# A change to a kernel

A Trainium2 kernel in raw Bass. Each change is traced through the code before it is run; then its result is given, and at the end why.

## The inputs

From the reference program:

~~~python
D_MODEL = 1024
BATCH = 1
SEQ = 512
DEPTH = 2
HEAD_DIM = 64
N_Q_HEADS = 8
N_KV_HEADS = 2
GQA_GROUP = N_Q_HEADS // N_KV_HEADS
WINDOW = 128
ROPE_THETA = 10000.0
RET_HEADS = 4
RET_QK_DIM = 128
RET_V_DIM = 2 * RET_QK_DIM
RET_CHUNK = 128
RET_THETA = 10000.0
D_FF = 4 * D_MODEL
EPS = 1e-6
ATT_Q = N_Q_HEADS * HEAD_DIM
ATT_KV = N_KV_HEADS * HEAD_DIM
RET_QK = RET_HEADS * RET_QK_DIM
RET_V = RET_HEADS * RET_V_DIM
SPLIT_SIZES = (ATT_Q, ATT_KV, ATT_KV, RET_QK, RET_QK, RET_V, RET_V, D_MODEL, D_MODEL)
W_IN = sum(SPLIT_SIZES)
SPLIT_POINTS = tuple(int(v) for v in np.cumsum(SPLIT_SIZES)[:-1])
CHUNK = 64
Q_BLOCK = 128
ATT_HEADS = 8
ATT_HEAD_DIM = 64
IDX_HEADS = 8
IDX_DIM = 64
TOPK_MAX = 256
ROPE_THETA_2 = 500000.0
ROPE_FRACTION_DIV = 4
GLA_HEADS = 4
GLA_DK = 128
GLA_DV = 256
GLA_GATE_RANK = 16
GLA_TAU = 16.0
D_FF_2 = 2816
CONV_WIDTH = 3
LN_EPS = 1e-5
DN_ALPHA = (2.0 * DEPTH) ** 0.25
DN_BETA = (8.0 * DEPTH) ** -0.25
IDXQ_WIDTH = IDX_HEADS * IDX_DIM
def setup_inputs(seed=0):
    out = dict(first_inputs(seed))
    for name, value in second_inputs(seed + 1).items():
        if name != "x":
            out[name + "_2"] = value
    return out
def setup_inputs(seed=0):
    import zlib
    import numpy as np
    out = dict(_drawn_inputs(seed))
    spreads = {}
    factors = {'sinks': 6.766,
     'gla_b_gate_2': 4.4,
     'gla_norm_g_2': 8.0,
     'b_mix_out_2': 2.699,
     'conv_b_2': 6.002}
    for name, (base, spread) in spreads.items():
        noise = np.random.default_rng([zlib.crc32(name.encode()), seed]).standard_normal(out[name].shape)
        drawn = base * np.exp(spread * noise) if base else spread * noise
        out[name] = __import__('jax').numpy.asarray(drawn.astype(out[name].dtype))
    for name, factor in factors.items():
        out[name] = (out[name] * factor).astype(out[name].dtype)
    return out
~~~

## The kernel

This version passes the check below. Parts that the changes do not touch are left out, as marked.

~~~python
from contextlib import ExitStack
import numpy as np
import concourse.bass as bass
from concourse import mybir
F32 = mybir.dt.float32
F32R = mybir.dt.float32r
I32 = mybir.dt.int32
ALU = mybir.AluOpType
ACT = mybir.ActivationFunctionType
AX = mybir.AxisListType.X
P = 128
D = 1024
S = 512
DEPTH = 2
KD = D // P
NB = S // P
EPS = 1e-6
LN_EPS = 1e-5
NEG = -1.0e30
TAKEN = -3.0e38
PANEL = 2048
HD = 64
WINDOW = 128
RET_HEADS, RET_QK, RET_V = 4, 128, 256
D_FF = 4 * D
FF1_GROUPS = 8
TOPK = min(256, S // 4)
GLA_HEADS, GLA_DK, GLA_DV, GLA_RANK, GLA_TAU = 4, 128, 256, 16, 16.0
D_FF2 = 2816
FF2_GROUPS = D_FF2 // (2 * P)
DN_ALPHA = (2.0 * DEPTH) ** 0.25
ROPE_ORDER = np.r_[0:16, 32:48, 16:32, 48:64]
NPA = 33 + 4 * FF1_GROUPS
# ... lines 34 to 39 stand in the diff
def _cols(w, n=256):
    return [_panel(w[:, c:c + n]) for c in range(0, w.shape[1], n)]
def _stream(i):
    out = []
    for l in range(DEPTH):
        w = i["w_in"][l]
        q, k, v, rq, rk, rv, rg, ga, gb = np.split(w, [512, 640, 768, 1280, 1792, 2816, 3840, 4864], axis=1)
        q = q.reshape(D, 2, 4, HD).transpose(0, 2, 1, 3)[..., ROPE_ORDER].reshape(D, 512)
        k = k.reshape(D, 2, HD)[..., ROPE_ORDER].reshape(D, 128)
        wa = i["w_a"][l].reshape(2, 4, HD, D).transpose(1, 0, 2, 3).reshape(512, D)
        qp = _cols(q)
        out += [qp[0], _panel(np.concatenate([k, v], 1)), qp[1]] + _cols(rq) + _cols(rk) + _cols(ga)
        rvp, rgp = _cols(rv), _cols(rg)
        out += [rvp[0]] + _cols(wa, 512) + [rgp[0]]
        for h in range(1, RET_HEADS):
            out += [rvp[h], rgp[h]]
        out += _cols(gb) + _cols(i["w_b"][l]) + _cols(i["w_out"][l])
        up = _cols(i["w_up"][l])
        down = [p for g in range(FF1_GROUPS) for p in _cols(i["w_down"][l][g * 512:(g + 1) * 512], 512)]
        out += up[0:2]
        for g in range(FF1_GROUPS):
            out += up[2 * g + 2:2 * g + 4] + down[2 * g:2 * g + 2]
    for l in range(DEPTH):
        w = i["w_in_2"][l]
        aq, ak, av, iq, ik, iw, gq, gk, gv, glr, gr, ga, gb = np.split(
            w, [512, 1024, 1536, 2048, 2112, 2120, 2632, 3144, 4168, 4184, 5208, 6232], axis=1)
        z = np.zeros((D, 1), np.float32)
        misc = _panel(np.concatenate([ik, glr, np.repeat(z, 16, 1), iw, np.repeat(z, 24, 1)], axis=1))
        out += _cols(iq) + [np.concatenate([misc, np.zeros((P, PANEL // 2), np.float32)], axis=1)] + _cols(aq) + _cols(ak) + _cols(av) + _cols(ga)
        gkp = _cols(gk)
# ... lines 70 to 88 left out
VA = dict(g_mix=0, g_mlp=8, sinks=16)
VB = dict(gla_g=0, b_mix=8, ln1_g=16, ln1_b=24, ln2_g=32, ln2_b=40, conv_b=48, conv_w=92, g_final=224)
VW = 232
def _vectors(i):
    out = np.zeros((2 * DEPTH, P, VW), np.float32)
    for l in range(DEPTH):
        a, b = out[l], out[DEPTH + l]
# ... lines 96 to 106 left out
CA = dict(ident=0, ones=128, decay=512, xi=1024, zeta=1536, mask=1540)
CB = dict(ident=0, ones=128, later=384, total=512, inv=514)
# ... lines 109 to 147 left out
class Steps:
    def __init__(self, eng, name, sem, marks, sems):
        self.eng, self.name, self.sem, self.marks, self.sems = eng, name, sem, marks, sems
        self.n = 0
    def after(self, *names, own=True):
        need = {}
        for name in names:
            if name is None or (name not in self.marks and not self.marks.get("complete")):
                continue
            who, n = self.marks[name]
            need[who] = max(need.get(who, 0), n)
        if own:
            need[self.name] = self.n
        for who, n in need.items():
            if n > 0:
                self.eng.wait_ge(self.sems[who], n)
    def done(self, instruction, *name):
        instruction.then_inc(self.sem, 1)
        self.n += 1
        if name:
            self.marks[name if len(name) > 1 else name[0]] = (self.name, self.n)
def program(nc, stream, x_in, consts_in, rot_in, vec_in, wgate_in, pos_in, out, marks):
    ctx = ExitStack()
    with ctx:
        def sb(name, shape, dt=F32):
            return ctx.enter_context(nc.sbuf_tensor(name, shape, dt))
        def sem(name):
            return ctx.enter_context(nc.semaphore(name))
        X = sb("x", [P, KD, S])
        XH, XL = sb("x_hi", [P, KD, S], F32R), sb("x_lo", [P, KD, S], F32R)
        with nc.sbuf_tensor("scratch", [P, 2 * KD, S], F32) as scratch:
            YSCR = scratch
        YH, YL = sb("y_hi", [P, KD, S], F32R), sb("y_lo", [P, KD, S], F32R)
        WH, WL = sb("w_hi", [P, 2, PANEL], F32R), sb("w_lo", [P, 2, PANEL], F32R)
        RAW = sb("w_raw", [P, 2, PANEL])
        with nc.sbuf_tensor("arena", [P, 28, S], F32) as arena:
            AR = arena
        sb("arena_lower", [P, 12, S])
        OWN_H, OWN_L = {}, {}
        for p in range(2):
            OWN_H[p], OWN_L[p] = sb("own_hi%d" % p, [P, PANEL], F32R), sb("own_lo%d" % p, [P, PANEL], F32R)
        TMP = sb("tmp", [P, 4, S])
        CT = sb("ct", [P, CW])
        ROT = sb("rotary", [P, 2, S])
        VEC = sb("vec", [P, 2, VW])
        ST = sb("stats", [P, 108])
        WG = sb("w_gate", [P, S])
        PS = ctx.enter_context(nc.psum_tensor("ps", [P, 8, S], F32))
        raw_full = [sem("raw_full0"), sem("raw_full1")]
        hi_ready, lo_ready = sem("hi_ready"), sem("lo_ready")
# ... lines 198 to 204 stand in the diff
        conv_begun, tap_added, gelu_done = sem("conv_begun"), sem("tap_added"), sem("gelu_done")
        block = ctx.enter_context(nc.Block())
        def unit(a, n=1):
            return AR[:, a:a + n, :]
        G = unit(20, 8)
        SB = unit(0, 8)
        n_consts = [0]
        def const_dma(eng, dst, src, name):
            if n_consts[0]:
                eng.wait_ge(const_loaded, 16 * n_consts[0])
            eng.dma_start(dst, src).then_inc(const_loaded, 16)
            n_consts[0] += 1
            marks[name] = ("const", 16 * n_consts[0])
        def at_a(l):
            n = NPA * l
            return dict(q=n, kv=n + 1, rq=n + 3, rk=n + 5, ga=n + 7, rv0=n + 11, wa=n + 12, rv=n + 13, gb=n + 21, wb=n + 25,
                        wo=n + 29, ff=n + 33)
        def at_b(l):
            n = DEPTH * NPA + NPB * l
            return dict(iq=n, misc=n + 2, q=n + 3, k=n + 5, v=n + 7, ga=n + 9, gq=n + 13, gk=n + 15, wa=n + 17,
                        gv=n + 19, gb=n + 27, wb=n + 31, wo=n + 35, ff=n + 39)
        own_place = {at(l)["ff"] + p: p for at in (at_a, at_b) for l in range(DEPTH) for p in range(2)}
        own_place.update({at_b(l)["ff"] + 3 * FF2_GROUPS - 2 + p: p for l in range(DEPTH) for p in range(2)})
        own_place.update({at_b(l)["iq" if l == 0 else "misc"] + p: p for l in range(DEPTH) for p in range(2)})
        def columns_used(c):
            return PANEL // 2 if c == at_b(1)["misc"] else PANEL
        def high(c):
            return OWN_H[own_place[c]] if c in own_place else WH[:, c % 2, :]
        def low(c):
            return OWN_L[own_place[c]] if c in own_place else WL[:, c % 2, :]
        @block.sync
        def _(sp):
            for c in range(4):
                k = slice(2 * c, 2 * c + 2)
                sp.dma_start(X[:, k, :], x_in.rearrange("(k p) s -> p k s", p=P)[:, k, :]).then_inc(x_loaded[c], 16)
                marks[("x_in", c)] = ("x%d" % c, 16)
            sp.wait_ge(x_loaded[2], 16)
            with sp.Fori(0, NPANELS // 2) as i:
                for s in range(2):
                    sp.wait_ge(lo_ready, 2 * i + s + 1)
                    sp.dma_start(RAW[:, s, :], stream[bass.ds(2 * i + s, 1), :, :].rearrange("o p n -> p (o n)"))\
                        .then_inc(raw_full[s], 16)
            for k in range(KD):
                sp.wait_ge(sems["act"], marks.get(("b", DEPTH - 1, "ln2_x", k), ("act", 1))[1])
                sp.dma_start(out.rearrange("(k p) s -> p k s", p=P)[:, k, :], X[:, k, :]).then_inc(stored, 16)
            sp.wait_ge(stored, 16 * KD)
        @block.gpsimd
        def _(pool):
            pool.sem_inc(lo_ready, 2)
            def low_half(first, i, j):
                c = first + j
                for o in range(0, columns_used(c), S):
                    if o % (2 * S) == 0:
                        pool.wait_ge(hi_ready, 4 * i + 2 * c + o // (2 * S) + 1)
                    ins = nc.gpsimd.tensor_tensor(low(c)[:, o:o + S], RAW[:, c % 2, o:o + S], high(c)[:, o:o + S].bitcast(F32),
                                                  ALU.subtract)
                ins.then_inc(lo_ready, 1)
            first = 0
            for end in sorted(c for c, p in own_place.items() if p == 0) + [NPANELS]:
                if end > first:
                    with pool.Fori(0, (end - first) // 2) as i:
                        low_half(first, i, 0)
                        low_half(first, i, 1)
# ... lines 268 to 273 stand in the diff
            g1, g2 = FF1_GROUPS * DEPTH, FF2_GROUPS * l
            return 4 * (g1 + g2), 8 * (g1 + g2), 4 * g1 + 2 * g2
        def tiles_b(i):
            return ((8, 9), (10, 11), (12,), (0, 1), (2, 3), (4, 5), (6, 7))[i]
        def columns_b(j):
            return slice(P, S) if 8 <= j < 12 else slice(0, S)
        def dots_behind(j):
            return ((), (), (0, 1), (2, 3), (4, 5), (6, 7), (8, 9), (10, 11))[j]
        def mask_b(b):
            if b == 3:
                return YSCR[:, KD, :]
            o = 18 * S + (0, 128, 384)[b]
            return AR[:, :, :].rearrange("p a s -> p (a s)")[:, o:o + (b + 1) * P]
        def pairs_a(l):
            out = []
            for i in range(16):
                n, j = i // 4, i % 4
                k0, nk = max(n - 1, 0), min(n + 1, 2)
                out.append(dict(nk=nk * P, part=n, q=AR[:, j, n * P:(n + 1) * P], k=AR[:, 4, k0 * P:(k0 + nk) * P],
                                v=lambda kb, k0=k0: AR[:, 5, (k0 + kb) * P:(k0 + kb + 1) * P],
                                mask=CT[:, 1796 - nk * P:1796], sink=2 * j,
                                ready=[("a", l, "v_read"), ("a", l, "roped", 4)],
                                o=lambda m, n=n, j=j: AR[:, 14 + j:14 + j + m, n * P:(n + 1) * P]))
            return out
        def pairs_b(l):
            out = []
            for i in range(16):
                b, j = i // 4, i % 4
                out.append(dict(nk=(b + 1) * P, part=b, q=AR[:, j, b * P:(b + 1) * P], k=AR[:, 4 + j, 0:(b + 1) * P],
                                v=lambda kb, j=j: AR[:, 14 + kb, 2 * j * 64:(2 * j + 2) * 64],
# ... lines 304 to 307 left out
        def dots_kept(i, nk):
            return TMP[:, 2 * (i % 2):2 * (i % 2) + 2, 0:nk]
        def probs(i, nk):
            return YSCR[:, KD + 2:KD + 4, 0:nk] if i % 3 == 2 else TMP[:, 2 * (i % 3):2 * (i % 3) + 2, 0:nk]
# ... lines 312 to 335 left out
        def next_rot(l, t):
            return {("a", DEPTH - 1): 0}.get((t, l), l + 1 if t == "b" and l + 1 < DEPTH else None)
# ... lines 338 to 341 left out
        def bank_of(*name):
            return PS[:, marks.get(("bank",) + name, 0), :]
# ... lines 344 to 360 left out
        def _(pe):
            T = Steps(pe, "pe", sems["pe"], marks, sems)
# ... lines 363 to 420 left out
            def gemm_two(n, banks, ready, high_ready, name, columns):
                for p in range(2):
                    pe.wait_ge(lo_ready, n + p + 3)
                for j, b in enumerate(banks):
# ... lines 425 to 427 left out
                for k in range(KD):
                    T.after(high_ready(k), own=False)
                    for j, b in enumerate(banks):
# ... lines 431 to 433 left out
                    for j, b in enumerate(banks):
# ... lines 435 to 489 left out
            def offset_sum(t, l, which, bank, ready):
                T.after(ready, bank_reader[bank], own=False)
                mm = pe.matmul(PS[:, bank, :], CT[:, 128:256], X[:, 0, :], start=True, stop=True)
                T.done(mm, t, l, which + "_c")
                bank_reader[bank] = (t, l, which + "_shifted", KD - 1)
            def layer_sums(t, l, which, bank):
# ... lines 496 to 501 left out
                token_columns(TMP[:, 1, :], bank + 3, P, False, False)
                T.after((t, l, which + "_sum"), bank_reader[bank + 1], own=False)
                T.done(token_columns(TMP[:, 2, :], bank + 1, OWN_COLUMNS), t, l, which + "_tokens")
                T.after((t, l, which + "_sq", KD - 1), own=False)
                T.done(token_columns(square_of(which, KD - 1), bank + 3, P, False), t, l, which + "_ms")
                spread(bank + 2, (t, l, which + "_minus_mean"), (t, l, which + "_mean"), 0)
                bank_reader[bank + 1] = (t, l, which + "_token_ms")
                bank_reader[bank + 2] = (t, l, which + "_centered", KD - 1)
# ... lines 510 to 519 left out
            def inverse_deviation(bank, t, l, which):
                T.after((t, l, which + "_acc", KD - 2), bank_reader[bank], own=False)
                token_columns(TMP[:, 2, :], bank, P, True, False)
                T.after((t, l, which + "_sq", KD - 1), own=False)
                T.done(token_columns(TMP[:, (KD - 1) % 2, :], bank, P, False), t, l, which + "_ms")
# ... lines 525 to 529 left out
            def attention(pairs, l, t, fillers):
# ... lines 531 to 533 left out
                def scores(i):
                    nk = steps[i][0]["nk"]
                    for u, U in enumerate(steps[i]):
# ... lines 537 to 549 left out
                def outputs(i):
                    n = steps[i][0]["nk"] // P
                    T.after((t, l, "pt_read", i), (t, l, "o_read", i - 1) if i else bank_reader[2], own=False)
                    for u, U in enumerate(steps[i]):
# ... lines 554 to 585 left out
            def mixer_gemms(l, w, t, gates):
                ring[0] = 4
                for i, _ in enumerate(gates):
# ... lines 589 to 606 left out
            def ffn(l, t, ff, groups, kt, base_t, base_d, base_h, h_ready, behind_panel=None, behind_tile=None):
# ... lines 608 to 610 left out
                def first_up():
# ... lines 612 to 623 left out
                    offset_sum(t, l, "ln2", 4, (t, l, "x2_scaled", 0))
# ... lines 625 to 744 left out
            for l in range(DEPTH):
# ... lines 746 to 788 left out
                for h in range(RET_HEADS):
# ... lines 790 to 804 left out
                    for c in range(NB - 1):
                        mm = pe.matmul(PS[:, 6 + c // 2, (c % 2) * 256:(c % 2) * 256 + 256], TMP[:, 1, c * P:(c + 1) * P],
# ... lines 807 to 810 left out
                    for e in range(2):
                        for c in range(NB):
                            ps = PS[:, 4 + e, c * P:(c + 1) * P]
                            mm = pe.matmul(ps, v[:, c, e * P:(e + 1) * P], TMP[:, 0, c * P:(c + 1) * P],
                                           start=True, stop=(c == 0))
                            if c:
                                o = 4 * S + (c - 1) * 256 + e * P
                                mm = pe.matmul(ps, AR[:, o // S, o % S:o % S + P], TMP[:, 2, c * P:(c + 1) * P],
# ... lines 819 to 826 left out
                def sums_of_squares():
                    token_sums(TMP[:, 2, :], 6, (t, l, "n2_acc", KD - 1), (t, l, "n2_ms"))
# ... lines 829 to 834 left out
            for l in range(DEPTH):
# ... lines 836 to 919 left out
                def variance(h):
                    column_sums(lambda e: TMP[:, 0, :], 1, 3, lambda e: (t, l, "o_sq_sum", h),
# ... lines 922 to 961 left out
                for which in ("ln1", "ln2"):
                    if which == "ln2":
# ... lines 964 to 966 left out
                    if (which, l) != ("ln2", DEPTH - 1):
                        keep_clock(bank + 1, 2)
        @block.scalar
        def _(act):
            A = Steps(act, "act", sems["act"], marks, sems)
            def hi(c, k=0, i=0, used=None):
# ... lines 973 to 981 left out
                for o in range(0, columns_used(c), 2 * S):
                    act.activation(wh[:, o:o + 2 * S], RAW[:, s, o:o + 2 * S], ACT.Copy)\
                       .then_inc(hi_ready, PANEL // columns_used(c))
            def panel_used(c):
                who, n = marks.get(("panel", c), ("pe", 1))
                return sems[who], n
# ... lines 988 to 991 left out
            def read(name, dst, func=ACT.Copy, *after, **kw):
                A.after(name, *after)
                A.done(act.activation(dst, bank_of(*name), func, **kw), *(("read",) + name))
            def split_hi(dst, src, after, name, own=True):
                A.after(*after, own=own)
                A.done(act.activation(dst, src, ACT.Copy), *name)
# ... lines 998 to 1002 left out
            def norm_squares(t, l, which, x_ready):
                return squares(lambda k: X[:, k, :], KD, lambda k: TMP[:, k % 2, :], x_ready,
                               lambda k: (t, l, which + "_acc", max(k - 2, 1)) if k >= 2 else None, (t, l, which + "_sq"))
            def root(sums, n, eps, name, after):
                A.after(*after)
                e = 96 if eps == EPS else 97
                A.done(act.activation(TMP[:, 3, :], sums, ACT.Sqrt, scale=1.0 / n, bias=ST[:, e:e + 1]), *name)
            def attention(pairs, l, t, fillers):
# ... lines 1011 to 1028 left out
                def read_transposes(i):
                    w = len(steps[i]) * steps[i][0]["nk"]
                    A.after((t, l, "pt", i), (t, l, "o", i - 2) if i >= 2 else None)
                    A.done(act.activation(probs_t(i, w), PS[:, 6:8, 0:w], ACT.Copy), t, l, "pt_read", i)
                def read_outputs(i):
                    n = len(steps[i])
                    A.after((t, l, "o", i))
                    A.done(act.activation(steps[i][0]["o"](n), PS[:, 2, 0:n * P].rearrange("p (u s) -> p u s", u=n), ACT.Copy),
# ... lines 1037 to 1067 left out
            def mixer_gemms(l, w, t, gates, squared=iter(())):
# ... lines 1069 to 1082 left out
                for p in range(4):
                    if p > 1:
                        hi(w["wb"] + p + 1)
                    if t == "b" and p == 0:
                        for k in range(KD):
                            A.after()
                            A.done(act.activation(X[:, k, :], X[:, k, :], ACT.Identity, scale=DN_ALPHA,
# ... lines 1090 to 1104 left out
            def ffn(l, t, ff, groups, kt, base_t, base_d, base_h):
                per = 2 + (2 if kt == 4 else 1)
                base_c = base_d - 8 * FF1_GROUPS * DEPTH if kt == 2 else 0
# ... lines 1108 to 1131 left out
                def up(gc, gi, i):
# ... lines 1133 to 1135 left out
                    final = kt == 2 and gi == 0 and gc == groups - 1
                    for p in range(2):
# ... lines 1138 to 1140 left out
                        elif final:
# ... lines 1142 to 1150 left out
                        for m in range(2):
                            j = 2 * p + m
                            if kt == 2:
# ... lines 1154 to 1163 left out
                                if final and j == 2:
# ... lines 1165 to 1170 left out
                        if kt == 4:
                            for m in range(2):
# ... lines 1173 to 1176 left out
                                act.activation(YH[:, 4 * buf + j, :], AR[:, 4 + j, :], ACT.Copy).then_inc(hid_hi, 1)
                    if kt == 2:
                        act.wait_ge(hid_ready, base_h + 2 * g + 2)
                        if not (gi == 0 and gc == 0) and not final:
                            next_panel(gc - 1, gi, i)
                        for m in range(2):
                            if not (gi == 0 and gc < 2):
                                act.wait_ge(down_full, CREDIT + base_d + 8 * (g - 1))
                            act.activation(YH[:, 2 * buf + m, :], AR[:, 6 + m, :], ACT.Copy).then_inc(hid_hi, 1)
# ... lines 1186 to 1224 left out
            def norm(t, l, which, squared, bank, second_panel, to_x=False):
# ... lines 1226 to 1234 left out
                for k in range(KD):
                    if to_x and k == 4:
                        hi(second_panel + 1, used=panel_used(second_panel - 3))
                    src = X[:, k, :] if to_x else TMP[:, k % 2, :]
# ... lines 1239 to 1242 left out
            for l in range(DEPTH):
# ... lines 1244 to 1260 left out
                A.done(act.activation(AR[:, 5, :], PS[:, 6, :], ACT.Copy), t, l, "v_read")
# ... lines 1262 to 1287 left out
                def rv_reads(h):
                    hi(w["rv"] + 2 * h + 1)
                    for m in range(2):
                        read((t, l, "rv", h, m), values_a(h)[:, m, :], ACT.Copy, (t, l, "ao_lo", 3),
# ... lines 1292 to 1306 left out
                for h in range(RET_HEADS + 1):
                    run(reads)
                    if h < RET_HEADS:
                        A.after((t, l, "rkt", h), (t, l, "kv", h - 1) if h else (t, l, "pt"))
                        z = CA["zeta"] + h
                        A.done(act.activation(TMP[:, 1, :], PS[:, 5, :], ACT.Copy, scale=CT[:, z:z + 1]), t, l, "kz", h)
# ... lines 1313 to 1320 left out
                    if h < RET_HEADS:
# ... lines 1322 to 1325 left out
                        for e in range(2):
                            A.after((t, l, "r_lo", 2 * h - 1) if h else None)
                            A.done(act.activation(AR[:, 18 + e, :], PS[:, 4 + e, :], ACT.Copy), t, l, "r_copied", h, e)
# ... lines 1329 to 1331 left out
                def stream_hi(k):
                    A.after(("read", t, l, "wo", k), (t, l, "merged_read", k))
                    g = VA["g_mlp"] + k
                    A.done(act.activation(XH[:, k, :], X[:, k, :], ACT.Copy, scale=VEC[:, l % 2, g:g + 1]), t, l, "h2_hi", k)
# ... lines 1336 to 1345 left out
                A.done(act.activation(TMP[:, 2, :], PS[:, 7, :], ACT.Copy), t, l, "n2_spread_read")
# ... lines 1347 to 1349 left out
            norm("f", 0, "n1", norm_squares("f", 0, "n1", lambda k: ("a", DEPTH - 1, "ffn_out", k)), 4,
                 at_b(0)["misc"], to_x=True)
            const_dma(act, VEC[:, 1, :], vec_in[3], "vec3")
            for l in range(DEPTH):
# ... lines 1354 to 1360 left out
                for i in range(7):
                    if i > 2:
                        hi(w["iq"] + i + 1, used=panel_used(w["iq"] + i - 3) if l and i < 5 else None)
                    for j in tiles_b(i):
                        if j == 12:
                            A.after((t, l, "q", j))
                            A.done(act.activation(AR[:, 18, :], bank_of(t, l, "q", j), ACT.Copy), t, l, "small_copied")
                            A.done(act.activation(AR[64:128, j, :], bank_of(t, l, "q", j)[0:64, :], ACT.Copy))
                            A.done(act.activation(AR[0:64, j, :], bank_of(t, l, "q", j)[0:64, :], ACT.Copy),
                                   "read", t, l, "q", j)
                        else:
                            c = columns_b(j)
                            A.after((t, l, "q", j))
                            A.done(act.activation(AR[:, j, c], bank_of(t, l, "q", j)[:, c], ACT.Copy), "read", t, l, "q", j)
# ... lines 1375 to 1377 left out
                def tok_read(name, p, m):
                    u0 = (14 if name == "av" else 4) + 2 * m
                    A.after((t, l, name, p, m))
                    A.done(act.activation(AR[:, u0:u0 + 2, p * 256:(p + 1) * 256],
                                          bank_of(t, l, name, p, m).rearrange("p (a b) -> p a b", a=2), ACT.Copy),
# ... lines 1383 to 1413 left out
                for n in range(NB):
                    A.after((t, l, "gate", n))
                    A.done(act.activation(TMP[:, n, :], PS[:, 4 + n, :], ACT.Abs), t, l, "gate_abs", n)
                for n in range(NB):
                    A.after((t, l, "gate_abs", n), own=False)
                    A.done(act.activation(TMP[:, n, :], TMP[:, n, :], ACT.Exp, scale=-1.0), t, l, "gate_exp", n)
                for n in range(NB):
                    A.after((t, l, "gate_exp", n), own=False)
                    A.done(act.activation(TMP[:, n, :], TMP[:, n, :], ACT.Ln, bias=1.0), t, l, "soft", n)
                hi(w["gv"])
                def decay_read(n):
                    A.after((t, l, "decay", n), (t, l, "la", 3))
                    A.done(act.activation(TMP[:, n, :], PS[:, decay_bank(n), :], ACT.Exp), t, l, "decay_read", n)
# ... lines 1427 to 1435 left out
                def gv_reads(h):
                    hi(w["gv"] + max(2 * h, 1))
                    for m in range(2):
                        A.after((t, l, "gv_mean", h, m), (t, l, "g_out", h - 2, 7) if h >= 2 else None)
                        for c in range(2):
                            e, mean = slice(256 * c, 256 * c + 256), 4 * (h % 2) + 2 * m + c
                            A.done(act.activation(AR[:, 14 + 2 * (h % 2) + m, e], bank_of(t, l, "gv", h, m)[:, e],
                                                  ACT.Identity, bias=ST[:, mean:mean + 1]), "read", t, l, "gv", h, m)
# ... lines 1444 to 1455 left out
                def gla_squares(h):
                    for e in range(2):
                        A.after((t, l, "o_copied", h, e), (t, l, "kd", 3), (t, l, "o_ms", h - 1) if h else None)
                        A.done(act.activation(TMP[:, e, :], AR[:, 18 + e, :], ACT.Square), t, l, "o_sq", h, e)
# ... lines 1460 to 1470 left out
                for h in range(GLA_HEADS + 1):
                    if h:
                        gla_squares(h - 1)
                    run(reads)
                    if h:
                        root(PS[:, 3, :], GLA_DV, LN_EPS, (t, l, "o_ms_read", h - 1), [(t, l, "o_ms", h - 1), "eps"])
                    run(reads)
                    if h:
                        gla_hi(h - 1)
                    run(reads)
                    if h < GLA_HEADS:
                        for e in range(2):
                            A.after((t, l, "g_out", h, 7), (t, l, "r_lo", 2 * h - 1) if h else None)
                            A.done(act.activation(AR[:, 18 + e, :], PS[:, 6 + e, :], ACT.Copy, scale=GLA_DK ** -0.5),
                                   t, l, "o_copied", h, e)
                        marks[(t, l, "o_out_read", h)] = ("act", A.n)
                        if h + 1 < GLA_HEADS:
                            run(reads)
                def layer_squares(which):
                    return squares(lambda k: X[:, k, :], KD, lambda k: square_of(which, k),
                                   lambda k: ("read", t, l, "wo", k) if which == "ln1" else (t, l, "ffn_out", k),
                                   lambda k: None, (t, l, which + "_sq"))
                squaring = layer_squares("ln1")
                mixer_gemms(l, w, t, gates, squaring)
                for which, gain in (("ln1", VB["ln1_g"]), ("ln2", VB["ln2_g"])):
                    if which == "ln2":
                        if l + 1 < DEPTH:
                            hi(at_b(l + 1)["iq"] + 1)
                        warm_root()
                        squaring = layer_squares("ln2")
                    for _ in squaring:
                        pass
# ... lines 1503 to 1508 stand in the diff
                            b = VEC[:, l % 2, gain + k + 8:gain + k + 9]
                            A.after((t, l, which + "_scaled", k), own=False)
                            A.done(act.activation(XH[:, k, :], X[:, k, :], ACT.Identity, bias=b), t, l, which + "_hi", k)
                            if which == "ln2":
                                marks[(t, l + 1, "x_hi", k)] = ("act", A.n)
                        j = k - 2
                        if j >= 0:
                            b = VEC[:, l % 2, gain + j + 8:gain + j + 9]
                            A.after((t, l, which + "_scaled", j), (t, l, which + "_split", j) if split else None, own=False)
                            if which == "ln1":
                                A.after((t, l, "ln1_b"), own=False)
                                A.done(act.activation(X[:, j, :], X[:, j, :], ACT.Identity, scale=DN_ALPHA,
                                                      bias=ST[:, 8 + j:9 + j]), t, l, "x2_scaled", j)
                            else:
                                A.done(act.activation(X[:, j, :], X[:, j, :], ACT.Identity, bias=b), t, l, "ln2_x", j)
                        if which == "ln2" and l + 1 < DEPTH and k in (3, KD + 1):
                            hi(at_b(l + 1)["misc"] + (0 if k == 3 else 1))
                        if (which, k) == ("ln1", 3):
                            hi(w["ff"] + 2, used=panel_used(w["wo"] + 2))
                        if (which, k) == ("ln1", KD + 1):
                            hi(w["ff"] + 3, used=panel_used(w["wo"] + 3))
                    if which == "ln1":
                        ffn(l, t, w["ff"], FF2_GROUPS, 2, *bases(t, l))
        @block.vector
        def _(dve):
            V = Steps(dve, "dve", sems["dve"], marks, sems)
            dve.sem_inc(down_added, CREDIT)
            V.done(dve.memset(ST[:, 96:97], EPS))
            V.done(dve.memset(ST[:, 97:98], LN_EPS), "eps")
# ... lines 1538 to 1540 left out
            def rope(x, swap, name, after, part=TMP[:, 2, :], columns=slice(0, S)):
# ... lines 1542 to 1548 left out
                V.done(dve.tensor_tensor(x, x, part, ALU.add), *name)
            def inverse_root(after):
                V.after(*after)
                V.done(dve.reciprocal(TMP[:, 3, :], TMP[:, 3, :]))
            def sums(src, ready, name):
                for k in range(1, KD if name[2] == "n2_acc" else KD - 1):
                    a = src(0) if k == 1 else TMP[:, 2, :]
                    V.after(ready(0) if k == 1 else None, ready(k))
                    V.done(dve.tensor_tensor(TMP[:, 2, :], a, src(k), ALU.add), *name, k)
                    yield
            def square_sums(t, l, which):
                return sums(lambda k: TMP[:, k % 2, :], lambda k: (t, l, which + "_sq", k), (t, l, which + "_acc"))
            def shift(t, l, which, k):
                V.after((t, l, which + "_c"), (t, l, "x_scaled" if which == "ln1" else "x2_scaled", k), own=False)
                V.done(dve.scalar_tensor_tensor(X[:, k, :], PS[:, 4, :], -1.0 / P, X[:, k, :], ALU.mult, ALU.add),
                       t, l, which + "_shifted", k)
            def layer_tile(t, l, which, m):
                added = {2: (1,), 3: (2,), 4: (3,), 5: (4,), 6: (5,)} if which == "ln1" else {3: (1,), 4: (2,), 5: (3,), 6: (4,)}
                if m:
                    V.after()
                    V.done(dve.tensor_tensor(TMP[:, 2, :], X[:, 0, :] if m == 1 else TMP[:, 2, :], X[:, m, :], ALU.add),
                           t, l, which + "_sum")
                for k in added.get(m, ()):
                    V.after((t, l, which + "_sq", k - 1), (t, l, which + "_sq", k))
                    V.done(dve.tensor_tensor(TMP[:, 1, :], square_of(which, 0) if k == 1 else TMP[:, 1, :],
                                             square_of(which, k), ALU.add), t, l, which + "_sq_sum")
# ... lines 1575 to 1577 left out
            def norm(t, l, which, gain, to_x=False):
# ... lines 1579 to 1581 left out
                def dst(k):
                    return X[:, k, :] if to_x else TMP[:, k % 2, :]
# ... lines 1584 to 1588 left out
                for k in range(KD + 1):
                    if k < KD:
                        V.after(*[hi_name(k - 2), lo_name(k - 2)] if k >= 2 else [(t, l, which + "_spread")], own=False)
                        V.done(dve.scalar_tensor_tensor(dst(k), X[:, k, :], gains[:, k:k + 1], PS[:, spread_bank, :],
# ... lines 1593 to 1596 left out
            def attention(pairs, l, t, beside):
                steps = steps_of(pairs, t)
                last = len(steps) - 1
                def maxima(i):
# ... lines 1601 to 1604 left out
                    for u, U in enumerate(steps[i]):
                        for v in range(2):
# ... lines 1607 to 1609 left out
                            V.done(dve.tensor_tensor_reduce(pr[:, v, e], U["mask"], PS[:, 4 + v, e], -(HD ** -0.5), least,
                                                            ALU.add, ALU.min, ST[:, c + 4 + h:c + 5 + h]), t, l, "s_read", i)
# ... lines 1612 to 1616 left out
                def normalise(i):
# ... lines 1618 to 1621 left out
                    if steps[i][0]["sink"] is not None:
                        V.done(dve.tensor_tensor(sums, sums, ST[:, c + 12:c + 12 + 2 * n], ALU.add))
# ... lines 1624 to 1653 left out
            def angles(l):
# ... lines 1655 to 1660 left out
                V.done(dve.tensor_scalar(turns, angle, 1.0 / (2 * np.pi), 12582912.0, ALU.mult, ALU.add))
                V.after()
                V.done(dve.tensor_scalar(turns, turns, 12582912.0, None, ALU.subtract))
                for part in (6.28125, 2 * np.pi - 6.28125):
                    V.after()
                    V.done(dve.scalar_tensor_tensor(angle, turns, -part, angle, ALU.mult, ALU.add))
                V.after()
                V.done(dve.tensor_scalar(angle, angle, -3.1415925, 3.1415925, ALU.max, ALU.min), "b", l, "angle")
            def rot_tables(l):
# ... lines 1670 to 1674 left out
                V.done(dve.tensor_scalar(ROT[:, 0, :], AR[:, 12, :], -2.0, 1.0, ALU.mult, ALU.add), "b", l, "rot_tables")
            def mixer_gemms(l, t):
# ... lines 1677 to 1679 left out
                for m in range(8):
# ... lines 1681 to 1684 left out
                    V.done(dve.tensor_tensor(G[:, m, :], G[:, m, :], SB[:, m, :], ALU.add), t, l, "merged", m)
# ... lines 1686 to 1689 left out
                def stream_lo(k):
                    g = VA["g_mlp"] + k
                    V.after((t, l, "h2_hi", k), own=False)
                    V.done(dve.scalar_tensor_tensor(XL[:, k, :], X[:, k, :], VEC[:, l % 2, g:g + 1],
# ... lines 1694 to 1698 left out
                for m in range(8):
                    V.after((t, l, "wo", m))
                    V.done(dve.tensor_tensor(X[:, m, :], X[:, m, :], bank_of(t, l, "wo", m), ALU.add), "read", t, l, "wo", m)
# ... lines 1702 to 1713 left out
            def ffn(l, t, groups, kt, base_t, base_d, base_h, adding):
                base_c = (base_d - 8 * FF1_GROUPS * DEPTH) // 2 if kt == 2 else 0
                V.after()
                if kt == 2:
                    for k in range(KD):
                        shift(t, l, "ln2", k)
                    V.after()
                def up(gc, gi, i):
# ... lines 1722 to 1724 left out
                    for p in range(2):
                        if kt == 2:
                            for m in range(2):
                                j = 2 * p + m
                                ch = 2 * g + m + (2 * FF2_GROUPS if p else 0)
                                for tap in (1, 2):
# ... lines 1731 to 1736 left out
                                    ins = dve.scalar_tensor_tensor(AR[:, j, tap:S], PS[:, j, 0:n], wv, AR[:, j, tap:S],
                                                                   ALU.mult, ALU.add)
                                    ins.then_inc(tap_added if tap == 1 else up_read, 1)
                        if kt == 4:
                            for m in range(2):
# ... lines 1742 to 1747 left out
                                dve.scalar_tensor_tensor(AR[:, j, :], PS[:, j, :], 0.0, TMP[:, 2, :], ALU.max, ALU.mult)\
# ... lines 1749 to 1769 left out
                def down(gc, gi, i):
                    g = gc + gi * i
                    for m in range(8):
                        dve.wait_ge(down_full, CREDIT + base_d + 8 * g + m + 1)
                        dve.wait_ge(down_added, CREDIT + base_d + 8 * g + m - 7)
                        dve.tensor_tensor(X[:, m, :], X[:, m, :], PS[:, 4 + m % 4, :], ALU.add).then_inc(down_added, 1)
# ... lines 1776 to 1780 left out
                def down_pair(g):
                    for m in range(8):
                        dve.wait_ge(down_full, CREDIT + base_d + 8 * g + 2 * m + 2)
                        dve.wait_ge(down_added, CREDIT + base_d + 8 * g + m - 7)
                        dve.tensor_tensor(X[:, m, :], X[:, m, :], PS[:, 4 + m % 4, :], ALU.add).then_inc(down_added, 2)
                        dve.wait_ge(down_added, CREDIT + base_d + 8 * g + 2 * m + 2)
                        layer_tile(t, l, "ln2", m)
# ... lines 1788 to 1804 left out
            for l in range(DEPTH):
                t = "a"
                for b in range(4):
                    marks[(t, l, "mask", b)] = marks.get("consts_a", ("const", 16))
# ... lines 1809 to 1828 left out
                for h in range(RET_HEADS + 1):
                    if h:
                        V.after((t, l, "r_sq", h - 1, 0), (t, l, "r_sq", h - 1, 1))
                        V.done(dve.tensor_tensor(AR[:, 2, :], AR[:, 2, :], AR[:, 3, :], ALU.add), t, l, "r_sq_sum", h - 1)
                    if h < RET_HEADS:
                        dec, xi = CA["decay"] + h * P, CA["xi"] + h * P
                        V.after((t, l, "rs", h), (t, l, "r_out", h - 1, 1) if h else (t, l, "pt"))
                        V.done(dve.tensor_tensor(chunks(TMP[:, 0, :]), chunks(PS[:, 4, :]), per_chunk(dec), ALU.mult),
                               t, l, "rs_decayed", h)
                        V.after()
                        V.done(dve.tensor_tensor(chunks(TMP[:, 2, :]), chunks(AR[:, 6 + h, :]), per_chunk(xi), ALU.mult),
                               t, l, "qx", h)
                    if h:
                        inverse_root([(t, l, "r_ms_read", h - 1)])
                        for e in range(2):
                            V.after((t, l, "r_copied", h - 1, e))
                            V.done(dve.tensor_tensor(AR[:, 18 + e, :], AR[:, 18 + e, :], TMP[:, 3, :], ALU.mult))
# ... lines 1846 to 1848 left out
                    if h < RET_HEADS:
# ... lines 1850 to 1853 left out
                        for c in (1, 2):
                            ps = PS[:, 6, 256:512] if c == 1 else PS[:, 7, 0:256]
                            V.after()
                            V.done(dve.scalar_tensor_tensor(flat[:, 256 * c:256 * c + 256], flat[:, 256 * c - 256:256 * c],
                                                            g_chunk, ps, ALU.mult, ALU.add), t, l, "state", h, c + 1)
# ... lines 1859 to 1864 left out
                ffn(l, t, FF1_GROUPS, 4, *bases(t, l), square_sums(*(("a", l + 1) if l + 1 < DEPTH else ("f", 0)), "n1"))
            norm("f", 0, "n1", VB["g_final"], to_x=True)
            for l in range(DEPTH):
# ... lines 1868 to 1889 left out
                def weigh(i):
                    b = 1 + i // 4
                    sc = mask_b(b)
                    for u in (2 * i, 2 * i + 1):
# ... lines 1894 to 1899 left out
                        else:
                            V.done(dve.scalar_tensor_tensor(sc, src, wcol, sc, ALU.mult, ALU.add), t, l, "acc", u)
# ... lines 1902 to 1925 left out
                for n in range(NB):
                    V.after((t, l, "soft", n), (t, l, "ao_hi", 3))
                    V.done(dve.scalar_tensor_tensor(AR[:, 8 + n, :], PS[:, 4 + n, :], 0.0, TMP[:, n, :],
                                                    ALU.min, ALU.subtract), t, l, "la", n)
                branch_gate(l, t)
                for n in range(NB):
                    V.after((t, l, "decay_read", n), *[("read", t, l, "gk", p, n // 2) for p in range(2)])
                    V.done(dve.tensor_tensor(AR[:, 4 + n, :], AR[:, 4 + n, :], TMP[:, n, :], ALU.mult), t, l, "kd", n)
                def state(h, c):
# ... lines 1935 to 1940 left out
                    else:
                        V.done(dve.scalar_tensor_tensor(new, old, ST[:, 64 + 8 * h + c:65 + 8 * h + c], ps,
                                                        ALU.mult, ALU.add), t, l, "state", h, c)
                def value_mean(h, m):
                    mean = ST[:, 4 * (h % 2) + 2 * m:4 * (h % 2) + 2 * m + 2]
                    V.after((t, l, "gv", h, m), ("read", t, l, "gv", h - 2, m) if h >= 2 else None)
                    V.done(dve.tensor_reduce(mean, bank_of(t, l, "gv", h, m).rearrange("p (c e) -> p c e", c=2), AX, ALU.add))
                    V.after()
                    V.done(dve.tensor_scalar(mean, mean, -1.0 / GLA_DV, None, ALU.mult), t, l, "gv_mean", h, m)
                def gate(h):
                    for e in range(2):
                        g = VB["gla_g"] + 2 * h + e
                        V.after((t, l, "o_sq", h, e))
                        V.done(dve.scalar_tensor_tensor(AR[:, 18 + e, :], AR[:, 18 + e, :], VEC[:, l % 2, g:g + 1],
                                                        TMP[:, 3, :], ALU.mult, ALU.mult))
# ... lines 1956 to 1961 left out
                for h in range(GLA_HEADS + 1):
                    for c in range(2):
                        if h < GLA_HEADS:
                            state(h, c)
                    if h + 1 < GLA_HEADS:
                        value_mean(h + 1, 1)
                    if h:
                        V.after((t, l, "o_sq", h - 1, 0), (t, l, "o_sq", h - 1, 1))
                        V.done(dve.tensor_tensor(TMP[:, 0, :], TMP[:, 0, :], TMP[:, 1, :], ALU.add), t, l, "o_sq_sum", h - 1)
                    for c in range(2, 4):
                        if h < GLA_HEADS:
                            state(h, c)
                    if h:
                        inverse_root([(t, l, "o_ms_read", h - 1)])
                    if h < GLA_HEADS:
                        state(h, 4)
                        state(h, 5)
                    if h:
                        gate(h - 1)
                    if h < GLA_HEADS:
                        state(h, 6)
                        state(h, 7)
                    if h + 2 < GLA_HEADS:
                        value_mean(h + 2, 0)
                    if h:
                        for e in range(2):
                            i = 2 * (h - 1) + e
                            lo(YL[:, i, :], AR[:, 18 + e, :], YH[:, i, :], [(t, l, "r_hi", i)], (t, l, "r_lo", i))
                mixer_gemms(l, t)
                for which in ("ln1", "ln2"):
# ... lines 1992 to 2000 stand in the diff
                        b = VB["ln1_b"]
                        V.after()
                        V.done(dve.tensor_scalar(ST[:, 8:16], VEC[:, l % 2, b:b + KD], DN_ALPHA, None, ALU.mult), t, l, "ln1_b")
                    V.after((t, l, which + "_tokens"))
                    V.done(dve.tensor_scalar(minus_mean, totals, -1.0 / D, None, ALU.mult), t, l, which + "_minus_mean")
                    V.after()
                    V.done(dve.tensor_tensor(ST[:, 4:8], minus_mean, totals, ALU.mult))
                    V.after((t, l, which + "_ms"))
                    V.done(dve.tensor_tensor(sums_of_squares, PS[:, bank + 3, 0:S:P], ST[:, 4:8], ALU.add), t, l, which + "_token_ms")
                    token_inverse(t, l, which)
                    centre_all(0)
# ... lines 2012 to 2018 stand in the diff
                            V.done(dve.scalar_tensor_tensor(X[:, k, :], X[:, k, :], VEC[:, l % 2, g:g + 1],
                                                            PS[:, bank + 3, :], ALU.mult, ALU.mult), t, l, which + "_scaled", k)
                        j = k - 1
                        if k and (which == "ln1" or l + 1 < DEPTH):
                            b = (VB["ln1_b"] if which == "ln1" else VB["ln2_b"]) + j
                            V.after((t, l, which + "_hi", j), own=False)
                            V.done(dve.scalar_tensor_tensor(XL[:, j, :], X[:, j, :], VEC[:, l % 2, b:b + 1],
                                                            XH[:, j, :].bitcast(F32), ALU.add, ALU.subtract),
                                   t, l, which + "_split", j)
                            marks[(t, l, "ln1_lo", j) if which == "ln1" else (t, l + 1, "x_lo", j)] = ("dve", V.n)
def kernel(**inputs):
    import concourse.bacc as bacc
    from concourse.bass_utils import run_bass_kernel_spmd
    i = {k: np.asarray(v) for k, v in inputs.items()}
    consts, rot = _constants()
    wgate = np.zeros((DEPTH, NB, 32, S), np.float32)
    for l in range(DEPTH):
        wgate[l, :, 0:GLA_RANK] = i["gla_w_gate_2"][l]
        wgate[l, :, GLA_RANK] = i["gla_b_gate_2"][l]
    arrays = {
        "stream": _stream(i), "x_t": np.ascontiguousarray(i["x"][0].T), "consts": consts, "rot": rot,
        "vectors": _vectors(i), "w_gate_in": wgate.reshape(DEPTH, P, S),
        "pos": np.ascontiguousarray(np.broadcast_to(i["positions_2"].astype(np.int32), (P, S))),
    }
    def build(marks):
        nc = bacc.Bacc("TRN2", target_bir_lowering=False, num_devices=1)
        args = [nc.dram_tensor(n, a.shape, mybir.dt.from_np(a.dtype), kind="ExternalInput").ap() for n, a in arrays.items()]
        args.append(nc.dram_tensor("y_t", (D, S), F32, kind="ExternalOutput").ap())
        program(nc, *args, marks)
        return nc
    marks = {}
# ... lines 2050 to 2054 left out
~~~

## The check

Each version is built for the chip and then run in the instruction-level simulator with its race detector on. The run must end, and the outputs must be finite and agree with the reference within bounds. A version can fail by a data race, a semaphore race, a deadlock, NaN or inf, wrong values, a read of memory that it has not written, or a refusal by the build. The simulator fills memory that was never written with NaN and refuses most reads of bytes that still belong to an earlier tile. The race detector takes semaphore waits and drains, with what follows from them, as order. Queue order serves between TensorE's matmuls and transposes, except in the row-tile case below; on another engine it does not order a compute instruction's write after an earlier compute instruction's read, whatever the distance. It also counts as data races, when nothing orders them, two engines on one PSUM bank and 32-partition quadrant, reads included; two matmuls from different row tiles of one tiling mode into one bank and quadrant; and two Pool instructions in which different Q7 cores both read or both write the same 16 partitions, the cores being counted from each operand's start partition. A wait on an engine's compute instruction covers its earlier compute instructions. Most reads of SBUF or PSUM bytes last written under another tensor's name are refused, padding included.

## Change 1, to the kernel above

~~~diff
--- before.py
+++ after.py
@@ -34,6 +34,7 @@
 NPB = 39 + 3 * FF2_GROUPS
 NPANELS = DEPTH * (NPA + NPB)
 CREDIT = 8
+POOL_CENTRED = (3, 4, 5, 6, 7)
 def _panel(rows):
     kt = rows.shape[0] // P
     return rows.reshape(kt, P, rows.shape[1]).transpose(1, 0, 2).reshape(P, -1)
@@ -198,7 +199,7 @@
         const_loaded, stored = sem("const_loaded"), sem("stored")
         x_loaded = [sem("x_loaded%d" % c) for c in range(4)]
         up_full, down_full, down_added = sem("up_full"), sem("down_full"), sem("down_added")
-        sems = dict(pe=sem("pe_done"), act=sem("act_done"), dve=sem("dve_done"), const=const_loaded,
+        sems = dict(pool=sem("pool_centred"), pe=sem("pe_done"), act=sem("act_done"), dve=sem("dve_done"), const=const_loaded,
                     up_full=up_full, down_full=down_full, down_added=down_added, x0=x_loaded[0], x1=x_loaded[1], x2=x_loaded[2],
                     x3=x_loaded[3])
         up_read, hid_ready, hid_hi, hid_lo = sem("up_read"), sem("hid_ready"), sem("hid_hi"), sem("hid_lo")
@@ -268,6 +269,11 @@
                 for c in range(end - (end - first) % 2, min(end + 2, NPANELS)):
                     low_half(c, 0, 0)
                 first = end + 2
+            t, l = "b", DEPTH - 1
+            pool.wait_ge(sems["act"], marks.get((t, l, "mean_kept"), ("act", 1))[1])
+            for n, k in enumerate(POOL_CENTRED):
+                pool.tensor_tensor(X[:, k, :], X[:, k, :], TMP[:, 3, :], ALU.add).then_inc(sems["pool"], 1)
+                marks[(t, l, "ln2_centered", k)] = ("pool", n + 1)
         def bases(t, l):
             if t == "a":
                 return 4 * FF1_GROUPS * l, 8 * FF1_GROUPS * l, 4 * FF1_GROUPS * l
@@ -1503,6 +1509,9 @@
                     A.after((t, l, which + "_token_ms"), "eps")
                     A.done(act.activation(ST[:, 100:104], ST[:, 100:104], ACT.Sqrt, scale=1.0 / D, bias=ST[:, 97:98]),
                            t, l, which + "_root")
+                    if which == "ln2" and l == DEPTH - 1:
+                        A.after((t, l, "ln2_mean"))
+                        A.done(act.activation(TMP[:, 3, :], PS[:, 2, :], ACT.Copy), t, l, "mean_kept")
                     split = which == "ln1" or l + 1 < DEPTH
                     for k in range(KD + 2):
                         if k < KD and split:
@@ -1992,9 +2001,11 @@
                     if which == "ln2":
                         ffn(l, t, FF2_GROUPS, 2, *bases(t, l), iter(()))
                     bank = 4 if which == "ln1" else 0
+                    final = which == "ln2" and l == DEPTH - 1
                     def centre_all(k):
-                        V.after((t, l, which + "_mean"), own=False)
-                        V.done(dve.tensor_tensor(X[:, k, :], X[:, k, :], PS[:, bank + 2, :], ALU.add), t, l, which + "_centered", k)
+                        V.after((t, l, "mean_kept") if final else (t, l, which + "_mean"), own=False)
+                        mean = TMP[:, 3, :] if final else PS[:, bank + 2, :]
+                        V.done(dve.tensor_tensor(X[:, k, :], X[:, k, :], mean, ALU.add), t, l, which + "_centered", k)
                     minus_mean, sums_of_squares = ST[:, 0:NB], ST[:, 100:104]
                     totals = PS[:, bank + 1, 0:NB * OWN_COLUMNS:OWN_COLUMNS]
                     if which == "ln1":
@@ -2012,7 +2023,7 @@
                     centre_all(1)
                     for k in range(KD + 1):
                         if k < KD:
-                            if k > 1:
+                            if k > 1 and not (final and k in POOL_CENTRED):
                                 centre_all(k)
                             V.after((t, l, which + "_centered", k), (t, l, which + "_spread"), own=False)
                             g = (VB["ln1_g"] if which == "ln1" else VB["ln2_g"]) + k
~~~

### Trace

1. The diff, hunk by hunk:
 - `POOL_CENTRED = (3, 4, 5, 6, 7)` is new.
 - `sems` gains `pool=sem("pool_centred")`.
 - The Pool block gains, after the low-half loops, one wait on `sems["act"]` and five adds `X[:, k, :] += TMP[:, 3, :]`. Each increments `pool_centred` and records the mark `("b", 1, "ln2_centered", k)`.
 - ScalarE, last ln2 only: a Copy of PSUM bank 2 into `TMP[:, 3, :]`, mark `mean_kept`, placed after `_root`.
 - VectorE, last ln2: `centre_all` waits on `mean_kept` and reads `TMP[:, 3, :]` instead of bank 2.
 - VectorE skips `centre_all(k)` for k in 3..7 there.

2. Marks and passes. In the first build pass Pool waits on `("act", 1)` by default. With `marks` filled it uses the count of `mean_kept`, and `DEPTH - 1` = 1 matches `l == DEPTH - 1` on ScalarE. The Pool marks are `("pool", 1)` for k=3 up to `("pool", 5)` for k=7. Does VectorE overwrite one of them? It calls `V.done(..., "_centered", k)` only for k = 0, 1, 2 in the final case, so the sets {0,1,2} and {3..7} are disjoint and cover all eight. The pass driver is left out, but every new name is produced on every pass.

3. Semaphore lookup. `after` does `self.eng.wait_ge(self.sems[who], n)`; with who = "pool" the new dictionary entry serves. Only Pool increments `pool_centred`, five times, and nothing clears it. The waits ask for 1..5, so no other increment can meet them.

4. Operand rules. The Pool add has two fp32 SBUF inputs and an SBUF output, 128 partitions each. The Trainium skill's PSUM page bars GpSimd from PSUM, which is why bank 2 is copied first. ScalarE may read fp32 PSUM and write SBUF. VectorE's new operands both start at partition 0, so its cross-quadrant hang does not arise. No SBUF is added.

5. Can ScalarE, VectorE, PE and Pool wait in a circle? PE order in `layer_sums` is `_tokens`, `_ms`, then the spread to bank 2 marked `_mean`, which needs `_minus_mean` from VectorE. VectorE does `_minus_mean`, then `_token_ms` after `_ms`, then `token_inverse`. ScalarE: `_root` after `_token_ms`, then the copy after `ln2_mean`. Neither needs anything from the centring. `token_inverse` needs `_root`, which ScalarE issues before the copy. `centre_all(0)` then waits for `mean_kept`, already reachable. Pool waits for the same mark. The chain is acyclic.

6. Does Pool ever reach the new wait while panels are still owed? The final `end` is NPANELS, and the new code follows all low halves. ScalarE's `mean_kept` needs the last FFN, which needs those low halves; they are issued earlier on Pool, not after the wait. No cycle there either.

7. Order of the Pool writes to X[3..7] against earlier accesses. VectorE wrote them last in `down_pair` with increments of `down_added`. It then executes `dve.wait_ge(down_added, CREDIT + base_d + 8 * g + 2 * m + 2)` before `layer_tile(t, l, "ln2", m)`, for m=7 as well. The `_sum` instructions and `_minus_mean` follow that. `_tokens` waits on `_sum`, `_minus_mean` on `_tokens`, `_mean` on `_minus_mean`, the copy on `_mean`, Pool on the copy. Earlier VectorE readers (`_sum` reads X[m]) are covered by the same chain.

8. ScalarE readers of X: `layer_squares("ln2")` reads X[k]. The `for _ in squaring: pass` precedes the copy, and `A.after((t, l, "ln2_mean"))` keeps own=True, waiting for every counted ScalarE instruction. PE's reading of X is limited to instructions no later than `_mean`, as printed; `offset_sum` reads X[0], which Pool leaves alone.

9. Is `TMP[:, 3, :]` free when the copy writes it? Printed users are `root`, `inverse_root`, attention and gate steps of earlier phases. `square_of` is left out; suppose its tiles include TMP 3. VectorE's reads of squares end in `_sq_sum`, before `_token_ms`, and `V.after((t, l, which + "_ms"))` has own=True. PE's read of the k=7 square is `_ms`, issued before `_mean`. ScalarE has waited on both `_token_ms` and `_mean`, so the slot is free even then. `sums` for n1 uses TMP 0..2 and does not run here, since this ffn gets `iter(())`. The body of `token_inverse` is unseen; the printed inputs and results of this stage are ST columns.

10. After the copy, who writes TMP 3? ScalarE's loop with `split` false writes only `X[:, j, :]`; VectorE's `_scaled` writes X. Pool and VectorE only read TMP 3. No write follows the reads.

11. Bank 2. The copy reads bank 2 after `ln2_mean`; the inverse spread goes to bank 3, the operand `PS[:, bank + 3, :]`. `keep_clock` is excluded by `(which, l) != ("ln2", DEPTH - 1)`. VectorE no longer touches bank 2 in this ln2, and its `totals` and `_ms` reads are banks 1 and 3. `bank_reader[2]` now resolves to pool 5, but nothing printed writes bank 2 afterwards. The unseen part of `layer_sums` had to leave bank 2 intact for the old VectorE reads too, so the mean cannot be overwritten there.

12. VectorE trips. k=0,1: centred by VectorE, `_scaled` waits on its own marks. k=2: centred in the loop, then waited. k=3: `V.after(("b",1,"ln2_centered",3), spread, own=False)` waits pool ≥ 1, then reads and writes X[3]. k=5 waits for 3, k=7 for 5. k=8 does no work because `l + 1 < DEPTH` is false. Each read of X[k] follows Pool's write.

13. Between Pool instructions: five different X tiles, the same start partition, the shared tile TMP 3 only read. Core k touches partitions 16k..16k+15 in each, so the stale-read warning about different Q7 cores does not apply. A Pool add reads nothing an earlier new add wrote.

14. Output. ScalarE's `ln2_x` waits on `_scaled` j, which follows Pool; SP waits on `ln2_x` before each store. The store is ordered behind everything. The value is the same fp32 sum X + mean, with the mean copied exactly enough through fp32 Copy.

15. Weighing. The riskiest new access is Pool's write of X[3..7] beside VectorE. The wait on `mean_kept` before it and the `_centered` wait in `_scaled` after it close both sides. The remaining doubt is in unseen helpers (`spread`, `token_inverse`, `square_of`). The forecast is that the version will pass.

Verdict before the run: it passes the check (chance of passing: 88 in 100).

### Result

The version passed the check. It also gave the right result on a Trainium2 chip.

## Why change 1 passed

A near version failed with a data race:

~~~text
PsumBankConflict: PSUM bank conflict (core 0): Activation READ(ps) and the earlier DVE READ(ps) both use PSUM bank 2, partitions 0-31, and nothing orders them: the earlier instruction is DVE instruction #2307 and engine Activation is only synchronized with DVE instructions through #2304.
Prior Instruction I-25784 : DVE TensorTensor wait:S[pe_done]>=721 out=[dt.float32@x_set+512:[[4096, 128], [1, 512]]] in=[dt.float32@x_set+512:[[4096, 128], [1, 512]], dt.float32@ps_set+1024:[[4096, 128], [1, 512]]] op=AluOpType.add  update:S[dve_done]++1
[cut]
~~~

From that version to this one:

~~~diff
--- before.py
+++ after.py
@@ -2002,7 +2002,9 @@
                         ffn(l, t, FF2_GROUPS, 2, *bases(t, l), iter(()))
                     bank = 4 if which == "ln1" else 0
+                    final = which == "ln2" and l == DEPTH - 1
                     def centre_all(k):
-                        V.after((t, l, which + "_mean"), own=False)
-                        V.done(dve.tensor_tensor(X[:, k, :], X[:, k, :], PS[:, bank + 2, :], ALU.add), t, l, which + "_centered", k)
+                        V.after((t, l, "mean_kept") if final else (t, l, which + "_mean"), own=False)
+                        mean = TMP[:, 3, :] if final else PS[:, bank + 2, :]
+                        V.done(dve.tensor_tensor(X[:, k, :], X[:, k, :], mean, ALU.add), t, l, which + "_centered", k)
                     minus_mean, sums_of_squares = ST[:, 0:NB], ST[:, 100:104]
                     totals = PS[:, bank + 1, 0:NB * OWN_COLUMNS:OWN_COLUMNS]
@@ -2022,5 +2024,5 @@
                     for k in range(KD + 1):
                         if k < KD:
-                            if k > 1 and not (which == "ln2" and l == DEPTH - 1 and k in POOL_CENTRED):
+                            if k > 1 and not (final and k in POOL_CENTRED):
                                 centre_all(k)
                             V.after((t, l, which + "_centered", k), (t, l, which + "_spread"), own=False)
~~~

The weakest place is PSUM bank 2 in the last ln2. ScalarE's new Copy reads `PS[:, 2, :]` into `TMP[:, 3, :]` once `ln2_mean` is reached. Had VectorE kept centring from the same bank after the same mark, nothing would order the two reads. The near version did this: its `centre_all` waited on `_mean` and read `PS[:, bank + 2, :]`. Its message names DVE instruction #2307, waiting `S[pe_done]>=721`, with `x_set+512` (k = 1) and `ps_set+1024` (bank 2) as inputs. ScalarE was synchronized with DVE only through #2304.

Here `V.after((t, l, "mean_kept") if final else ...)` makes VectorE wait for the Copy, and `mean = TMP[:, 3, :] if final else ...` takes its read off bank 2. The deciding rule, in the check and the message, is that two engines on one bank and 32-partition quadrant conflict, reads included. The Trainium skill's PSUM page agrees: ScalarE-read with VectorE-read raised `PSUM_COLLISION` in every measured execute. In ln1 and in the earlier layer's ln2 no such Copy is issued, so VectorE reading the bank there is safe from this pair.

Pool's adds are held by their wait on `mean_kept`, and `_scaled` by its wait on the `_centered` marks.

The trace in hindsight. Step 11 decided it: after `ln2_mean` the Copy reads bank 2 and "VectorE no longer touches bank 2 in this ln2". It does not spell out that two unordered reads would already conflict. Step 15 ranks Pool's write of `X[3..7]` as the riskiest access, while the near run failed at bank 2. Recounted: marks 1 to 5 for k = 3 to 7, VectorE centring k = 0, 1, 2, and `bank_reader[2]` resolving to pool 5 all stand. Steps 5, 9 and 11 rested partly on left-out lines (`token_inverse`, `square_of`, `layer_sums`), and step 2 on the unseen pass driver. The passing check settles those doubts for this build, and the correct chip run agrees.

To carry over. When a copy of a PSUM bank is added on ScalarE so that another engine can use the value, check that VectorE's reads of that bank are ordered against the copy or moved to its SBUF result, since two reads on one bank and quadrant also collide.
